# A change to a kernel

A Trainium2 kernel in Tile. Each change is traced through the code before it is run; then its result is given, and at the end why.

## The inputs

From the reference program:

~~~python
D_MODEL = 1024
BATCH = 1
SEQ = 256
DEPTH = 2
GRID_W = 64
CTX_LEN = 256
N_MIXERS = 2
N_A = (DEPTH + 1) // 2
N_B = DEPTH // 2
MLA_HEADS = 8
QK_NOPE = 128
QK_ROPE = 64
V_DIM = 128
QK_DIM = QK_NOPE + QK_ROPE
Q_LORA = 384
KV_LORA = 256
ROPE_THETA = 10000.0
Q_BLOCK = 128
GM_CHUNK = 128
GM_GROUPS = 8
GM_HALF = 2 * D_MODEL
GM_GROUP_DIM = GM_HALF // GM_GROUPS
FFN_HIDDEN = 4 * D_MODEL
N_MOD = 6
EPS = 1e-6
REL_BUCKETS = 32
REL_MAX_EXACT = 16
REL_MAX_DIST = 128
ATTN_HEADS = 8
GLA_HEADS = 4
GLA_DK = 64
GLA_DV = 128
GLA_RANK = 16
GLA_TAU = 16.0
GLA_CHUNK = 64
SWA_HEADS = ATTN_HEADS
SWA_KV_HEADS = 2
SWA_DH = 64
SWA_WINDOW = 128
MOBA_HEADS = ATTN_HEADS
MOBA_KV_HEADS = 2
MOBA_DH = 128
MOBA_BLOCK = 256
MOBA_TOPK = 3
MOBA_Q_CHUNK = 32
A_WIDTH = GLA_HEADS * GLA_DV
B_WIDTH = SWA_HEADS * SWA_DH
C_WIDTH = MOBA_HEADS * MOBA_DH
EVEN_WIDTH = A_WIDTH + B_WIDTH
EVEN_COLS = 2832
ODD_SPLITS = (C_WIDTH, MOBA_KV_HEADS * MOBA_DH, MOBA_KV_HEADS * MOBA_DH, C_WIDTH)
def setup_inputs(seed=0):
    out = dict(first_inputs(seed))
    for name, value in second_inputs(seed + 1).items():
        if name != "x":
            out[name + "_2"] = value
    return out
def setup_inputs(seed=0):
    import zlib
    import numpy as np
    out = dict(_drawn_inputs(seed))
    spreads = {}
    factors = {'ctx': 2.887,
     'norm_mix_g': 2.79,
     'mla_q_a_norm': 8.0,
     'mla_kv_a_norm': 8.0,
     'mla_q_norm': 8.0,
     'mla_k_norm': 8.0,
     'gm_ln_g': 4.91,
     'gm_ln_b': 8.0,
     'gm_bs': 4.926,
     'norm_gain_2': 3.822,
     'final_gain_2': 2.902,
     'rel_bias_2': 3.108,
     'gla_b_up_2': 3.451,
     'gla_norm_gain_2': 8.0,
     'swa_sinks_2': 8.0}
    for name, (base, spread) in spreads.items():
        noise = np.random.default_rng([zlib.crc32(name.encode()), seed]).standard_normal(out[name].shape)
        drawn = base * np.exp(spread * noise) if base else spread * noise
        out[name] = __import__('jax').numpy.asarray(drawn.astype(out[name].dtype))
    for name, factor in factors.items():
        out[name] = (out[name] * factor).astype(out[name].dtype)
    return out
~~~

## The kernel

This version passes the check below. Parts that the changes do not touch are left out, as marked.

~~~python
import math
from contextlib import ExitStack
import numpy as np
import concourse.bass as bass
import concourse.tile as tile
from concourse import mybir
from concourse._compat import with_exitstack
from concourse.masks import make_identity
F32 = mybir.dt.float32
F32R = mybir.dt.float32r
I32 = mybir.dt.int32
BF16 = mybir.dt.bfloat16
AF = mybir.ActivationFunctionType
ALU = mybir.AluOpType
AX = mybir.AxisListType
PSUM = bass.MemoryType.PSUM
DRAM = bass.MemoryType.DRAM
P = 128
D = 1024
S = 256
EPS = 1e-6
SLOT = 1024
N_RAW = 5
N_SPLIT = 6
AHEAD = 3
NB = 384
RS_MAGIC = -551520641.0
RS_A, RS_B, RS_C, RS_M = -2.668206250168118, 3.2009214969751634, -6.9879606582847655, 0.14064561923549743
class Stream:
    def __init__(self, nc, raw, hi, lo):
        self.nc, self.raw, self.hi, self.lo = nc, raw, hi, lo
        self.items = []
        self.n_dma = 0
        self.n_prep = 0
        self.parts = {}
        self.raws = {}
        self.order = []
        self.n_get = 0
        self.dma_limit = 1 << 30
        self.ahead = AHEAD
    def weight(self, ap, a, b):
        self.items.append(("w", ap, a, b))
        self.order.append(len(self.items) - 1)
    def action(self, ap, a, b, fn):
        self.items.append(("a", ap, a, b, fn))
    def raw_item(self, ap, a, b, fn):
        self.items.append(("a", ap, a, b, fn))
    def _dma(self):
        i = self.n_dma
        if i >= len(self.items):
            raise IndexError
        it = self.items[i]
        t = self.raw.tile([P, SLOT], F32, name="raw", tag="raw")
        v = t[:, :it[2] * it[3]].rearrange("p (a b) -> p a b", a=it[2])
        self.nc.sync.dma_start(out=v, in_=it[1])
        self.raws[i] = (t, v)
        self.n_dma += 1
    def _prep(self):
# ... lines 59 to 64 left out
        if it[0] == "w":
            hi = self.hi.tile([P, SLOT], F32R, name="whi", tag="whi")
            lo = self.lo.tile([P, SLOT], F32R, name="wlo", tag="wlo")
# ... lines 68 to 76 left out
    def start(self):
        while self.n_dma < min(len(self.items), self.dma_limit, N_RAW):
            self._dma()
    def upto(self, i):
        while self.n_prep <= min(i, len(self.items) - 1):
            self._prep()
    def get(self, held=0):
        w = self.n_get
        self.n_get += 1
        i = self.order[w]
        first = self.order[w - held]
        last = min(w + self.ahead, len(self.order) - 1, w - held + N_SPLIT - 1)
        self.upto(i)
        self.upto(min(self.order[last], self.dma_limit - 1))
        return self.parts.pop(i)
@with_exitstack
def fused_kernel(ctx: ExitStack, tc: tile.TileContext, a, out):
    nc = tc.nc
    pe, act, dve, pool = nc.tensor, nc.scalar, nc.vector, nc.gpsimd
    const = ctx.enter_context(tc.tile_pool(name="const", bufs=1))
    keep = ctx.enter_context(tc.tile_pool(name="keep", bufs=1))
    rawp = ctx.enter_context(tc.tile_pool(name="rawp", bufs=N_RAW))
    hip = ctx.enter_context(tc.tile_pool(name="hip", bufs=N_SPLIT))
    lop = ctx.enter_context(tc.tile_pool(name="lop", bufs=N_SPLIT))
    sm = ctx.enter_context(tc.tile_pool(name="sm", bufs=2))
    accp = ctx.enter_context(tc.tile_pool(name="accp", bufs=3, space=PSUM))
    wkp = ctx.enter_context(tc.tile_pool(name="wkp", bufs=4, space=PSUM))
    stp = ctx.enter_context(tc.tile_pool(name="stp", bufs=1, space=PSUM))
    dram = ctx.enter_context(tc.tile_pool(name="dram", bufs=1, space=DRAM))
    def acc():
        return accp.tile([P, 512], F32, name="acc", tag="acc")
    def wk():
        return wkp.tile([P, 512], F32, name="wk", tag="wk")
    def small(n, name, dt=F32):
        return sm.tile([P, n], dt, name=name, tag=name)
    def mm(o, l, r, start, stop_):
        pe.matmul(o, l, r, start=start, stop=stop_)
    def mm3(o, l, r, start, stop_):
        mm(o, l[0], r[0], start, False)
        mm(o, l[0], r[1], False, False)
        mm(o, l[1], r[0], False, stop_)
    def split(src, hi, lo):
        act.activation(out=hi, in_=src, func=AF.Copy)
        dve.tensor_tensor(out=lo, in0=src, in1=hi.bitcast(F32), op=ALU.subtract)
    def stt(o, i0, sc, i1, op0, op1, **kw):
        dve.scalar_tensor_tensor(out=o, in0=i0, scalar=sc, in1=i1, op0=op0, op1=op1, **kw)
    def tt(o, i0, i1, op):
        dve.tensor_tensor(out=o, in0=i0, in1=i1, op=op)
    def ts(o, i, s1, s2, op0, op1):
        dve.tensor_scalar(out=o, in0=i, scalar1=s1, scalar2=s2, op0=op0, op1=op1)
    def ts1(o, i, s1, op0):
        dve.tensor_scalar(out=o, in0=i, scalar1=s1, scalar2=None, op0=op0)
    def rsqrt(o, ss, n, inv, mul=1.0, pool_=None):
        pool_ = pool_ or sm
        v = pool_.tile([P, n], F32, name="rv", tag=f"rv{n > 16}")
        t = pool_.tile([P, n], F32, name="rt", tag=f"rt{n > 16}")
        y = pool_.tile([P, n], I32, name="ry", tag=f"ry{n > 16}")
# ... lines 134 to 137 left out
        def w():
            if n == 1:
                stt(t, yf, v, yf, ALU.mult, ALU.mult)
            else:
                tt(t, yf, yf, ALU.mult)
                tt(t, t, v, ALU.mult)
# ... lines 144 to 148 left out
    def rsqrt_pool(o, ss, n, inv, mul=1.0):
        def op(o_, i, s1, s2=None, op0=ALU.add, op1=None):
            if s2 is None:
                pool.tensor_scalar(out=o_, in0=i, scalar1=s1, scalar2=None, op0=op0)
            else:
                pool.tensor_scalar(out=o_, in0=i, scalar1=s1, scalar2=s2, op0=op0, op1=op1)
        def mul_(o_, i, j):
            pool.tensor_tensor(out=o_, in0=i, in1=j, op=ALU.mult)
# ... lines 157 to 172 left out
    def gained_split(o, g, hi, lo):
        act.activation(out=hi, in_=o, func=AF.Copy, scale=g)
        stt(lo, o, g, hi.bitcast(F32), ALU.mult, ALU.subtract)
    def square_sum(src, dst):
        j = sm.tile([P, D], BF16, name="junk", tag="junk", bufs=1)
        n = src.shape[-1]
        act.activation(out=j[:, :n], in_=src, func=AF.Square, accum_out=dst)
    cc = const.tile([P, 8, 32], F32, name="cc")
    pool.memset(cc, 0.0)
    craw = const.tile([P, 2, 8], F32, name="craw")
# ... lines 183 to 185 left out
    ident = const.tile([P, P], F32, name="ident")
    make_identity(nc, ident)
    ones = const.tile([P, P], F32, name="ones")
    pool.memset(ones, 1.0)
    sel = const.tile([P, 2], F32, name="sel")
    dve.tensor_reduce(out=sel, in_=ident.rearrange("p (q r) -> p r q", q=4)[:, 0:2, :], axis=AX.X, op=ALU.add)
    xT = keep.tile([P, 8, S], F32, name="xT")
    VEC = [[("ada_b", 96), ("norm_mix_g", 16)],
# ... lines 194 to 197 left out
    def columns(i, pool_, eng):
        n = sum(g[1] for g in VEC[i])
        rows = pool_.tile([n, P], F32, name=f"rows{i}")
        r = 0
        for nm, cnt in VEC[i]:
# ... lines 203 to 211 left out
        def finish():
            o = wk()
            pe.transpose(o[:, 0:n], rows, ident[0:n, 0:n])
            c = const.tile([P, n], F32, name=f"vcol{i}")
            act.activation(out=c, in_=o[:, 0:n], func=AF.Copy)
            r = 0
            for nm, cnt in VEC[i]:
                col[nm] = c[:, r:r + cnt]
                r += cnt
        return finish
    st = Stream(nc, rawp, hip, lop)
    def cols(w, k0, kn, c0, cn):
        return w[k0 * P:(k0 + kn) * P, c0:c0 + cn].rearrange("(k p) n -> p k n", p=P)
# ... lines 225 to 228 left out
    def ada_mac(i, chunk, j):
        def fn(v):
            if j == 0:
                if len(ada_pending) > 1:
                    ada_drain(1)
                t = keep.tile([P, D], F32, name="adaacc", tag="adaacc", bufs=2)
                ada_acc[i, chunk] = t
                ts1(t, v[:, 0, :], cc[:, 0, 0:1], ALU.mult)
            else:
                t = ada_acc[i, chunk]
                stt(t, v[:, 0, :], cc[:, j, 0:1], t, ALU.mult, ALU.add)
            if j == 7:
                ada_pending.append((i, chunk))
        return fn
    def ada_drain(n=99):
        while ada_pending and n > 0:
            n -= 1
            i, chunk = ada_pending.pop(0)
            t = ada_acc.pop((i, chunk))
            o = wk()
            for k in range(8):
                mm(o[:, k:k + 1], t[:, k * P:(k + 1) * P], ones[:, 0:1], True, True)
            c = const.tile([P, 8], F32, name=f"mod{i}_{chunk}")
# ... lines 252 to 255 left out
    def ada_need(i, *chunks):
        while any((i, c) not in mod for c in chunks):
            if ada_pending:
                ada_drain(1)
            else:
                st.upto(st.n_prep)
    def ada_items(lst):
        r = []
        for i, chunk in lst:
            for j in range(8):
                r.append(("a", adw[i][:, j:j + 1, chunk * D:(chunk + 1) * D], 1, D, ada_mac(i, chunk, j)))
        return r
    def add(weights, extra=()):
        e = ada_items(extra)
        n, done = len(weights), 0
        for i, w in enumerate(weights):
            while done < len(e) and done * n <= i * len(e):
                st.items.append(e[done])
                done += 1
            st.weight(*w)
        for x in e[done:]:
            st.items.append(x)
    def grid(w, rows, c0, c1, kt=4, cn=256):
        return [(cols(w, k, kt, c, cn), kt, cn) for c in range(c0, c1, cn) for k in range(0, rows // P, kt)]
    add([(cols(a["mla_wkv_a"][0], k2, 2, 0, 320), 2, 320) for k2 in range(0, 8, 2)])
    add([(cols(a["mla_wq_a"][0], k2, 2, 0, 384), 2, 384) for k2 in range(0, 8, 2)])
# ... lines 282 to 289 left out
    add(w1[:4])
    st.action(a["gm_ws"][0].rearrange("g p q -> p g q"), 8, P, lambda v: gm_weights(v))
    st.action(a["gm_bs"][0:1].rearrange("o g p -> o (g p)").to_broadcast([P, D]).unsqueeze(1), 1, D, lambda v: gm_bias(v))
    add(w1[4:], [(0, 5), (1, 0)])
    add(grid(a["ffn_w2"][0], 4096, 0, D), [(1, 1)])
# ... lines 295 to 299 left out
    bscr = dram.tile([8, 2 * NB], F32, name="bscr")
    for i, off in enumerate((NB, P, 0)):
        src = bass.AP(tensor=bscr.tensor, offset=bscr.offset + off, ap=[[1, P], [2 * NB, 8], [1, P]])
        st.action(src, 8, P, lambda v, i=i: bias_tile(i, v))
    add(w1[8:], [(1, 5)])
    add(grid(a["ffn_w2"][1], 4096, 0, D))
    we, wd = a["w_in_even_2"][0], a["w_in_odd_2"][0]
    AV, AG, AD = (512, 352), (1216, 336), (864, 352)
    def nat(w, c0, cn):
        return [(cols(w, k, 2, c0, cn), 2, cn) for k in range(0, 8, 2)]
    def pair(w, c0):
        return grid(w, D, c0, c0 + 256)
    def halves(w, order):
        return [(cols(w, 2 * k, 2, c, 512), 2, 512) for c in (0, 512) for k in order]
    EV_ORDER, OD_ORDER = (2, 0, 1, 3), (0, 1, 2, 3)
    add(nat(we, *AD) + pair(we, 2064) + pair(we, 1552) + pair(we, 2320) + pair(we, 256) + pair(we, 0) + pair(we, 1808)
        + nat(we, *AV) + nat(we, *AG) + pair(we, 2576))
    add(halves(a["w_out_even_2"][0], EV_ORDER))
    add(pair(wd, 1280) + pair(wd, 1024))
    for i in range(4):
        add(pair(wd, i * 256) + pair(wd, 1536 + i * 256))
    add(halves(a["w_out_odd_2"][0], OD_ORDER))
    gm = {}
    def gm_weights(v):
        both = late.tile([P, 24, P], F32, name="mixing", tag="tables")
        wsT, gm["bias"] = both[:, 0:8], both[:, 8:24]
        gm["wsT"] = wsT
        gm["rows"] = []
# ... lines 328 to 336 left out
    def gm_bias(v):
        b = gm["bias"]
        for c in range(16):
            g = c // 2
            stt(b[:, c], gm["rows"][g // 4][:, g % 4 * P:(g % 4 + 1) * P], col["gm_ln_b"][:, c:c + 1],
                v[:, 0, g * P:(g + 1) * P], ALU.mult, ALU.add)
    def bias_tile(i, v):
        if i == 0:
            gm["btile"] = late.tile([P, 24, P], F32, name="btile", tag="tables").rearrange("p (i h) k -> p i h k", i=3)
        for h4 in range(2):
            o = wk()
            mm(o, gm["flip"], v[:, h4 * 4:h4 * 4 + 4].rearrange("p h k -> p (h k)"), True, True)
            act.activation(out=gm["btile"][:, i, h4 * 4:h4 * 4 + 4].rearrange("p h k -> p (h k)"), in_=o, func=AF.Copy)
    def bias_rows(fp):
        rel = late.tile([33, 8], F32, name="rel")
        pool.memset(rel, -1e30)
        pool.dma_start(out=rel[0:32, :], in_=a["rel_bias_2"])
        gm["flip"] = late.tile([P, P], F32, name="flip")
        pool.dma_start(out=gm["flip"], in_=a["flip"])
        for i in range(2):
            tab = fp.tile([P, 512], F32, name="relu", tag="relu")[0:33, 0:NB]
# ... lines 358 to 360 left out
            brow = fp.tile([P, 512], F32, name="sq", tag="sq")[0:8, 0:NB]
            act.activation(out=brow, in_=o[0:8, 0:NB], func=AF.Copy)
            pool.dma_start(out=bscr[:, i * NB:(i + 1) * NB], in_=brow)
    def finish_tile(k, ps, g, nstat, by_col=False):
        xk = xT[:, k, :]
        if g is not None:
            stt(xk, ps, g[:, k:k + 1], xk, ALU.mult, ALU.add)
        else:
            tt(xk, xk, ps, ALU.add)
        sq = sm.tile([P, S], F32, name="sqx", tag="sqx")
        act.activation(out=sq, in_=xk, func=AF.Square)
        if by_col:
            for t in range(2):
                mm(nstat[:, t * 8 + k:t * 8 + k + 1], sq[:, t * P:(t + 1) * P], ones[:, 0:1], True, True)
        else:
            mm(nstat[:, 0:S], ones, sq, k == 0, k == 7)
    def new_stat():
        return stp.tile([P, 512], F32, name="stat", tag="stat")
    def out_proj(kt, rhs, finish):
        for j in range(4):
            y = [acc(), acc()]
            for b in range(kt // 4):
                w = st.get()
                for i in range(2):
                    c = slice(i * P, (i + 1) * P)
                    for k in range(4):
                        kk = b * 4 + k
                        mm3(y[i][:, 0:S], (w[0][:, k, c], w[1][:, k, c]), rhs(kk), kk == 0, kk == kt - 1)
            for i in range(2):
                finish(2 * j + i, y[i][:, 0:S])
    def out_halves(order, rhs, finish):
        for j in range(2):
            y = [acc(), acc(), acc(), wk()]
            for n, kp in enumerate(order):
                w = st.get()
                for i in range(4):
                    c = slice(i * P, (i + 1) * P)
                    for k in range(2):
                        mm3(y[i][:, 0:S], (w[0][:, k, c], w[1][:, k, c]), rhs(2 * kp + k), n == 0 and k == 0,
                            n == 3 and k == 1)
            for i in range(4):
                finish(4 * j + i, y[i][:, 0:S])
    def modulated(stat, scale, shift, hT):
        rb = sm.tile([P, S], F32, name="rstd", tag="rstd", bufs=1)
        rsqrt(rb, stat[:, 0:S], S, 1.0 / D)
        for k in range(8):
            t = sm.tile([P, S], F32, name="modt", tag="modt")
            hi, lo = hT[0][:, k, :], hT[1][:, k, :]
            stt(t, xT[:, k, :], scale[:, k:k + 1], rb, ALU.mult, ALU.mult)
            act.activation(out=hi, in_=t, func=AF.Identity, bias=shift[:, k:k + 1])
            stt(lo, t, shift[:, k:k + 1], hi.bitcast(F32), ALU.add, ALU.subtract)
    def transposed_pair(rhs, bank=wk):
        ws = [st.get(), st.get(1)]
        o = bank()
        for i in range(2):
            c = slice(i * P, (i + 1) * P)
            for k in range(8):
                w = ws[k // 4]
                mm3(o[:, i * S:(i + 1) * S], (w[0][:, k % 4, c], w[1][:, k % 4, c]), (rhs[0][:, k], rhs[1][:, k]),
                    k == 0, k == 7)
        return o
    with ExitStack() as es:
        m1 = es.enter_context(tc.tile_pool(name="m1", bufs=1))
        cqT = [m1.tile([P, 3, S], F32R, name=f"cqT{i}") for i in range(2)]
        ckT = [m1.tile([P, 2, 512], F32R, name=f"ckT{i}") for i in range(2)]
        kpe = m1.tile([P, 4, 64], F32, name="kpe")
        sspe = m1.tile([P, 4], F32, name="sspe")
        rk = m1.tile([P, 4], F32, name="rk")
        rq = m1.tile([P, 2], F32, name="rq")
        rq2 = m1.tile([P, 2], F32, name="rq2")
        ropeq = [m1.tile([P, 2, 64], F32, name=f"ropeq{i}") for i in range(2)]
        qk1 = m1.tile([P, 1], F32, name="qk1")
        def rope(dst, src, tab, t, heads, rot):
            b = lambda ap, n: ap.unsqueeze(1).to_broadcast([P, heads] + n)
            g = lambda ap: ap.rearrange("p h (g f e) -> p h g f e", g=2, f=2)
            tg = tab[1][:, t, :].rearrange("p (g f e) -> p g f e", g=2, f=2)
            for f in range(2):
                tt(g(rot)[:, :, :, f], g(src)[:, :, :, 1 - f], b(tg[:, :, f], [2, 16]), ALU.mult)
            tt(dst, src, b(tab[0][:, t, :], [64]), ALU.mult)
            tt(dst, dst, rot, ALU.add)
        with ExitStack() as e0:
            m0 = e0.enter_context(tc.tile_pool(name="m0", bufs=1))
            vec = [columns(0, m0, nc.sync), columns(1, m0, pool)]
            xc = m0.tile([P, 4, D], F32, name="xc")
            adr = {}
            def ada_dma(k):
                adr[k] = m0.tile([P, 8, 2, P], F32, name="adr", tag="adr", bufs=4)
                for chunk in range(2):
                    nc.sync.dma_start(out=adr[k][:, :, chunk], in_=adw[0][:, :, chunk * D + k * P:chunk * D + (k + 1) * P])
# ... lines 450 to 453 left out
            cosn = m0.tile([P, 2, 64], F32, name="cosn")
            sinn = m0.tile([P, 2, 64], F32, name="sinn")
            gpe = m0.tile([P, 2, 64], F32, name="gpe")
            ropek = [m0.tile([P, 2, 64], F32, name=f"ropek{i}") for i in range(2)]
# ... lines 458 to 466 left out
            kva = [acc(), acc(), acc(), stp.tile([P, 512], F32, name="stat", tag="stat")]
            mcs, hcs, cps = {}, {}, {}
            cT = m0.tile([P, 8, S], F32, name="cT")
            hx = [m0.tile([P, 8, S], F32R, name=f"hx{i}") for i in range(2)]
            rr = m0.tile([P, 4], F32, name="rr")
            ss4 = m0.tile([P, 4], F32, name="ss4")
            rb = m0.tile([P, 512], F32, name="rb")
            def col_sum(k):
                w = adr.pop(k)
                o = wk()
                for j in range(8):
                    q = slice(j % 4 * 32, j % 4 * 32 + 32)
                    mm(o[q, 0:S], cc[:, j, :], w[:, j].rearrange("p c n -> p (c n)"), j < 4, j >= 4)
                if k + 4 < 8:
                    ada_dma(k + 4)
                cps[k] = o
            def col_copy(k):
                m2 = m0.tile([P, S], F32, name="m2", tag="m2", bufs=2)
                act.activation(out=m2, in_=cps[k][:, 0:S], func=AF.Copy)
                cps[k] = m2
            def col_turn(k):
                m2 = cps[k]
                o = cps[k] = wk()
                for chunk in range(2):
                    mm(o[:, chunk * 2:chunk * 2 + 2], m2[:, chunk * P:(chunk + 1) * P], sel, True, True)
            def col_end(k):
                o = cps.pop(k)
                mc = m0.tile([P, 4], F32, name="mc", tag="mc", bufs=3)
                ts1(mc[:, 0:2], o[:, 0:2], ada_b[0][:, k:k + 1], ALU.add)
                ts(mc[:, 2:4], o[:, 2:4], ada_b[0][:, 8 + k:9 + k], 1.0, ALU.add, ALU.add)
                ts1(mc[:, 2:4], mc[:, 2:4], gmix[0][:, k:k + 1], ALU.mult)
                mcs[k] = mc
            def mod_h(k):
                mc = mcs.pop(k)
                hc = [m0.tile([P, S], F32R, name=f"hc{i}", tag=f"hc{i}", bufs=2) for i in range(2)]
                dst = ((xT, (hx[0][:, k, :], hx[1][:, k, :])), (cT, hc))
                tmp = [sm.tile([P, S], F32, name="modt", tag="modt") for _ in range(2)]
                for s_, (src, _) in enumerate(dst):
                    stt(tmp[s_], src[:, k, :], mc[:, 2 + s_:3 + s_], rb[:, s_ * S:(s_ + 1) * S], ALU.mult, ALU.mult)
                for s_, (_, (hi, lo)) in enumerate(dst):
                    act.activation(out=hi, in_=tmp[s_], func=AF.Identity, bias=mc[:, s_:s_ + 1])
                for s_, (_, (hi, lo)) in enumerate(dst):
                    stt(lo, tmp[s_], mc[:, s_:s_ + 1], hi.bitcast(F32), ALU.add, ALU.subtract)
                hcs[k] = hc
            def kv_down(k, wkv, side):
                for t4 in (2 * side, 2 * side + 1):
                    tok = slice(t4 % 2 * P, (t4 % 2 + 1) * P)
                    hk = [hcs[k][i][:, tok] if side else hx[i][:, k, tok] for i in range(2)]
                    mm3(kva[t4][:, 0:320], hk, (wkv[0][:, k % 2, :], wkv[1][:, k % 2, :]), k == 0, k == 7)
            with tc.manual_schedule(engines={mybir.EngineType.PE, mybir.EngineType.DVE, mybir.EngineType.Activation}):
# ... lines 517 to 534 left out
                for t4 in range(4):
                    diag = m0.tile([P, P], F32, name="diag", tag="diag", bufs=2)
# ... lines 537 to 577 left out
            ssk = m0.tile([P, 4], F32, name="ssk")
            ckn = xc[:, :, 0:256]
            rot = m0.tile([P, 1, 64], F32, name="rot")
# ... lines 581 to 605 left out
            ssq = m0.tile([P, 2], F32, name="ssq")
# ... lines 607 to 617 left out
        m2p = es.enter_context(tc.tile_pool(name="m2p", bufs=2))
        m3p = es.enter_context(tc.tile_pool(name="m3p", bufs=1))
        qn = [m3p.tile([P, 8, S], F32R, name=f"qn{i}") for i in range(2)]
        qp = [m3p.tile([P, 4, S], F32R, name=f"qp{i}") for i in range(2)]
        rqh = m3p.tile([P, 4, 2, 2], F32, name="rqh")
        kv = {}
        def proj_q(p):
            wa, wb = st.get(), st.get(1)
            q = m2p.tile([P, 2, 2, 192], F32, name="q", tag="q")
# ... lines 627 to 636 left out
            qr = m2p.tile([P, 2, 2, 64], F32, name="qr", tag="qr", bufs=1)
            rot = m2p.tile([P, 2, 64], F32, name="rotq", tag="rotq", bufs=1)
# ... lines 639 to 654 left out
        def proj_kv(p):
            w = st.get()
            n = m2p.tile([P, 4, 2, 2, P], F32, name="kvn", tag="kvn")
# ... lines 658 to 672 left out
            kr = m2p.tile([P, 4, 2, 64], F32, name="kr", tag="kr")
# ... lines 674 to 679 left out
        def trans_k(p):
            d = kv[p]
            for i in range(2):
                d["kn", i] = m2p.tile([P, 2, 512], F32R, name=f"kn{i}", tag=f"kn{i}")
                d["kp", i] = m2p.tile([P, 512], F32R, name=f"kp{i}", tag=f"kp{i}")
# ... lines 685 to 695 left out
        def a_scores(u):
            h, t = units[u]
            d, hh = kv[h // 2], h % 2
            o = wk()
            tok = slice(t * P, (t + 1) * P)
            r = slice(hh * 64, hh * 64 + 64)
            mm3(o, (qn[0][:, h, tok], qn[1][:, h, tok]), (d["kn", 0][:, hh], d["kn", 1][:, hh]), True, False)
            mm3(o, (qp[0][r, h // 2, tok], qp[1][r, h // 2, tok]), (d["kp", 0][r], d["kp", 1][r]), False, True)
            S_ps[u] = o
        def a_softmax(u):
# ... lines 706 to 711 left out
            e = m2p.tile([P, 512], F32, name="pr", tag="pr", bufs=3)
# ... lines 713 to 717 left out
        def a_trans(u):
            e = P_sb.pop(u)
            h, t = units[u]
            o = wk()
            for j in range(4):
                pe.transpose(o[:, j * P:(j + 1) * P], e[:, j * P:(j + 1) * P], ident)
            if t == 0:
                PT[h] = m2p.tile([P, 4, S], F32, name="pT", tag="pT")
            tok = slice(t * P, (t + 1) * P)
            act.activation(out=PT[h][:, :, tok], in_=o.rearrange("p (k q) -> p k q", k=4), func=AF.Copy)
        def a_out(h):
            d, hh = kv[h // 2], h % 2
            pt = PT.pop(h)
            o = acc()
            for j in range(4):
                mm(o[:, 0:S], d["n"][:, j, hh, 1], pt[:, j], j == 0, j == 3)
            split(o[:, 0:S], qn[0][:, h], qn[1][:, h])
# ... lines 735 to 763 left out
    late = ctx.enter_context(tc.tile_pool(name="late", bufs=1))
    def new_hT():
        return [late.tile([P, 8, S], F32R, name=f"hT{i}", tag=f"hT{i}") for i in range(2)]
    def ffn(i, stat, by_col=False):
        hT = new_hT()
        ada_need(i, 3, 4)
        modulated(stat, mod[i, 4], mod[i, 3], hT)
        with ExitStack() as es:
            fp = es.enter_context(tc.tile_pool(name=f"ffn{i}", bufs=2))
            f1 = es.enter_context(tc.tile_pool(name=f"ffnh{i}", bufs=1))
            if i == 0:
                bias_rows(fp)
            hid = [f1.tile([P, 32, S], F32R, name=f"hid{j}") for j in range(2)]
            for g in range(16):
                o = transposed_pair(hT)
                r = fp.tile([P, 512], F32, name="relu", tag="relu")
                q = fp.tile([P, 512], F32, name="sq", tag="sq")
# ... lines 781 to 791 left out
    hT = new_hT()
    ada_need(1, 0, 1)
    modulated(stat, mod[1, 1], mod[1, 0], hT)
    with ExitStack() as es:
        gp = es.enter_context(tc.tile_pool(name="gp", bufs=2))
        g1 = es.enter_context(tc.tile_pool(name="g1", bufs=1))
        v = g1.tile([P, 2, 2048], F32, name="v")
        wsT, biasT = gm["wsT"], gm["bias"]
        ug = [g1.tile([P, 16, S], F32R, name=f"ug{i}") for i in range(2)]
        stats = [g1.tile([P, 4, 6], F32, name=f"stats{t}") for t in range(2)]
# ... lines 802 to 813 left out
        for t in range(2):
            mv = small(2, "mv")
            r = small(1, "rx")
            dve.bn_aggr(out=mv, in_=stats[t])
            rsqrt(r, mv[:, 1:2], 1, 1.0)
# ... lines 819 to 822 left out
        for n in range(8):
            o = transposed_pair(hT)
            u = gp.tile([P, 2, S], F32, name="u", tag="u", bufs=3)
            act.activation(out=u.rearrange("p c t -> p (c t)"), in_=o, func=AF.Gelu)
            m = acc()
            tmp = gp.tile([P, 2, S], F32, name="mixed", tag="mixed")
# ... lines 829 to 837 left out
        ada_need(1, 2)
        stat = new_stat()
        out_proj(16, lambda k: (ug[0][:, k], ug[1][:, k]), lambda k, ps: finish_tile(k, ps, mod[1, 2], stat))
    stat = ffn(1, stat, True)
    def head_scores(q, k, own_first):
        o = wk()
        if own_first:
            mm(o[:, 0:P], q[:, P:S], k[:, P:S], True, True)
            mm(o[:, P:S], q[:, P:S], k[:, 0:P], True, True)
        else:
            mm(o[:, 0:S], q[:, P:S], k, True, True)
        mm(o[:, S:NB], q[:, 0:P], k[:, 0:P], True, True)
        return o
    def head_softmax(o, h, own_first, scale, pool_, sink=None):
        s = pool_.tile([P, NB], F32, name="hs", tag="hs", bufs=3)
        i0 = 1 if own_first else 0
        two = lambda ap: ap.rearrange("p (i k) -> p i k", i=2)
        stt(two(s[:, 0:S]), two(o[:, 0:S]), scale[:, 1:2], gm["btile"][:, i0:i0 + 2, h], ALU.mult, ALU.add)
        stt(s[:, S:NB], o[:, S:NB], scale[:, 0:1], gm["btile"][:, 1, h], ALU.mult, ALU.add)
        nm = small(2, "nm2")
        su = small(2, "su2")
        rng = (slice(S, NB), slice(0, S))
        for t in range(2):
            dve.tensor_reduce(out=nm[:, t:t + 1], in_=s[:, rng[t]], axis=AX.X, op=ALU.max, negate=True)
        if sink is not None:
            ts1(nm, nm, sink[1], ALU.min)
        for t in range(2):
            act.activation(out=s[:, rng[t]], in_=s[:, rng[t]], func=AF.Exp, bias=nm[:, t:t + 1],
                           accum_out=su[:, t:t + 1])
        if sink is not None:
            es_ = small(2, "es2")
            act.activation(out=es_, in_=nm, func=AF.Exp, bias=sink[0])
            tt(su, su, es_, ALU.add)
        dve.reciprocal(out=su, in_=su)
        for t in range(2):
            ts1(s[:, rng[t]], s[:, rng[t]], su[:, t:t + 1], ALU.mult)
        return s
    def head_trans(s, own_first, pool_):
        o = wk()
        for j, src in enumerate((2, 1, 0) if own_first else (2, 0, 1)):
            pe.transpose(o[:, j * P:(j + 1) * P], s[:, src * P:(src + 1) * P], ident)
        pt = pool_.tile([P, NB], F32, name="hpt", tag="hpt", bufs=3)
        act.activation(out=pt, in_=o[:, 0:NB], func=AF.Copy)
        return pt
    def head_out(o, v0, v1, pt):
        mm(o, v0, pt[:, 0:S], True, False)
        mm(o[:, P:S], v1, pt[:, S:NB], False, True)
    def gained(gain):
        hT = new_hT()
        for k in range(8):
            t = sm.tile([P, S], F32, name="modt", tag="modt")
            ts1(t, xT[:, k, :], gain[:, k:k + 1], ALU.mult)
            split(t, hT[0][:, k, :], hT[1][:, k, :])
        return hT
    def factors(stat, pool_, scale):
        s_ = small(2, "ssx")
        rc, rs, rh = [pool_.tile([P, 2], F32, name=n) for n in ("rc", "rs", "rh")]
        dve.tensor_reduce(out=s_, in_=stat[:, 0:16].rearrange("p (t k) -> p t k", t=2), axis=AX.X, op=ALU.add)
        rsqrt(rc, s_, 2, 1.0 / D)
        ts1(rs, rc, scale, ALU.mult)
        ts1(rh, rc, 0.5, ALU.mult)
        return rc, rs, rh
    def along(rc, pool_):
        o = wk()
        for t in range(2):
            diag = pool_.tile([P, P], F32, name=f"diag{t}")
            ts1(diag, ident, rc[:, t:t + 1], ALU.mult)
            mm(o[:, t * P:(t + 1) * P], ones, diag, True, True)
        rb = [pool_.tile([P, S], F32, name=f"rb{i}") for i in range(2)]
        for i in range(2):
            act.activation(out=rb[i], in_=o[:, 0:S], func=AF.Copy, scale=(1.0, 0.5)[i])
        return [r.unsqueeze(1).to_broadcast([P, 2, S]) for r in rb]
    def natural(hT, cn, kb, evac):
        ws_ = [st.get(i) for i in range(8 // kb)]
        ps = [acc(), acc()]
        for t in range(2):
            tok = slice(t * P, (t + 1) * P)
            for kk in range(8):
                w = ws_[kk // kb]
                mm3(ps[t][:, 0:cn], (hT[0][:, kk, tok], hT[1][:, kk, tok]), (w[0][:, kk % kb], w[1][:, kk % kb]),
                    kk == 0, kk == 7)
            evac(t, ps[t])
    def gate_pair(hT, g, rbh, pool_):
        o = transposed_pair(hT, acc)
        x = pool_.tile([P, 2, S], F32, name="halfx", tag="halfx", bufs=1)
        tt(x, o.rearrange("p (h t) -> p h t", h=2), rbh, ALU.mult)
        act.activation(out=g, in_=x, func=AF.Tanh)
        stt(g, g, 1.0, x, ALU.add, ALU.mult)
    with ExitStack() as es:
        ep = es.enter_context(tc.tile_pool(name="ep", bufs=1))
        e2 = es.enter_context(tc.tile_pool(name="e2", bufs=2))
        U = ep.tile([P, P], F32, name="U")
        V = ep.tile([P, P], F32, name="V")
        M = ep.tile([P, P], F32, name="M")
# ... lines 932 to 934 left out
        wup = ep.tile([17, 256], F32, name="wup")
        pool.dma_start(out=wup[0:16, :], in_=a["gla_w_up_2"][0])
        pool.dma_start(out=wup[16:17, :], in_=a["gla_b_up_2"])
        sink = ep.tile([P, 8], F32, name="sink")
        pool.dma_start(out=sink, in_=a["swa_sinks_2"].to_broadcast([P, 8]))
        nsink = ep.tile([P, 8], F32, name="nsink")
        ts1(nsink, sink, -1.0, ALU.mult)
        adT = ep.tile([32, S], F32, name="adT")
        pool.memset(adT, 1.0)
        attT = [ep.tile([P, 4, P], F32, name=f"attT{i}") for i in range(2)]
        for par in range(2):
            pool.memset(attT[par], 0.0)
        cT = [ep.tile([P, 8, S], F32R, name=f"cT{i}") for i in range(2)]
        rc, rs, rh = factors(stat, ep, 0.125)
        hT = gained(g2[0])
        av = ep.tile([P, 2, 512], F32, name="av")
        adn = ep.tile([P, 2, 16], F32, name="adn")
        ag = ep.tile([P, 2, 512], F32, name="ag")
        kn = ep.tile([P, 2, 256], F32, name="knat")
        kbv = ep.tile([P, 2, 256], F32, name="kbv")
        def ev(dst, lo_, src):
            def fn(t, ps):
                act.activation(out=dst[:, t, lo_:lo_ + src.stop - src.start], in_=ps[:, src], func=AF.Copy,
                               scale=rc[:, t:t + 1])
            return fn
        def ev_gate(lo_, src):
            def fn(t, ps):
                g = ag[:, t, lo_:lo_ + src.stop - src.start]
                act.activation(out=g, in_=ps[:, src], func=AF.Tanh, scale=rh[:, t:t + 1])
                stt(g, g, 1.0, ps[:, src], ALU.add, ALU.mult)
            return fn
        def ev_ad(t, ps):
            ev(adn, 0, slice(160, 176))(t, ps)
            ev(av, 352, slice(0, 160))(t, ps)
            ev_gate(0, slice(176, 352))(t, ps)
        natural(hT, 352, 2, ev_ad)
        rb2, rbh = along(rc, ep)
        o = wk()
        for t in range(2):
# ... lines 974 to 978 left out
        la = ep.tile([P, 3, 256], F32, name="la", tag="la")[:, 0:2]
        laf = la.rearrange("p t d -> p (t d)")
        kd = ep.tile([P, 2, 256], F32, name="kd")
        kdf = kd.rearrange("p t d -> p (t d)")
        z2 = kdf
        act.activation(out=z2, in_=z, func=AF.Abs)
        act.activation(out=z2, in_=z2, func=AF.Exp, scale=-1.0)
        act.activation(out=z2, in_=z2, func=AF.Ln, bias=1.0)
        stt(laf, z, 0.0, z2, ALU.min, ALU.subtract)
        natural(hT, 256, 4, ev(kbv, 0, slice(0, 256)))
        bqT = ep.tile([P, 4, S], F32, name="bqT")
        bgT = ep.tile([P, 4, S], F32, name="bgT")
        def queries(i):
            o = transposed_pair(hT, acc)
            act.activation(out=bqT[:, 2 * i:2 * i + 2].rearrange("p h t -> p (h t)"), in_=o, func=AF.Copy)
        queries(0)
        kdup = ep.tile([P, 2, 2, P], F32, name="kdup", tag="kdup")
        bkT = ep.tile([P, 2, S], F32, name="bkT")
# ... lines 997 to 1005 left out
        bv = kbv[:, :, 128:256]
        ops = {}
        def head(h):
            r = slice((h % 2) * 64, (h % 2) * 64 + 64)
            s_ = head_scores(bqT[r, h // 2, :], bkT[r, h // 4, :], False)
            s_ = head_softmax(s_, h, False, rs, e2, (sink[:, h:h + 1], nsink[:, h:h + 1]))
            pt = head_trans(s_, False, e2)
            if h % 2 == 0:
                ops[h // 2] = wk()
            o = ops[h // 2]
            g = h // 4
            head_out(o[r, 0:S], bv[:, 0, g * 64:(g + 1) * 64], bv[:, 1, g * 64:(g + 1) * 64], pt)
            if h % 2 == 1:
                tmp = sm.tile([P, S], F32, name="modt", tag="modt")
                tt(tmp, o[:, 0:S], bgT[:, h // 2, :], ALU.mult)
                split(tmp, cT[0][:, 4 + h // 2], cT[1][:, 4 + h // 2])
        gate_pair(hT, bgT[:, 0:2], rbh, e2)
        head(0)
# ... lines 1024 to 1030 left out
        eb = ep.tile([P, 2, S], F32, name="eb")
        ebr = ep.tile([P, 2, S], F32, name="ebr")
        enb = ep.tile([P, 512], F32, name="enb")
        act.activation(out=eb.rearrange("p k t -> p (k t)"), in_=bT, func=AF.Exp)
        act.activation(out=enb, in_=bT, func=AF.Exp, scale=-1.0)
        act.activation(out=kdf, in_=dif, func=AF.Exp)
        tt(ebr, eb, rb2, ALU.mult)
        natural(hT, 256, 4, ev(kn, 0, slice(0, 256)))
        head(1)
# ... lines 1040 to 1044 left out
        ke = ep.tile([P, 2, S], F32, name="ke", tag="kdup")
        tt(ke.rearrange("p k t -> p (k t)"), kT, enb, ALU.mult)
        qe = ebr
        o = transposed_pair(hT, acc)
        stt(qe.rearrange("p k t -> p (k t)"), o, 0.125, ebr.rearrange("p k t -> p (k t)"), ALU.mult, ALU.mult)
        head(2)
# ... lines 1051 to 1059 left out
        queries(1)
        head(3)
# ... lines 1062 to 1070 left out
        stt_ = ep.tile([P, 3, 256], F32, name="state", tag="la").rearrange("p n (r e) -> p n r e", r=2)
# ... lines 1072 to 1078 left out
        natural(hT, 336, 2, ev_gate(176, slice(0, 336)))
        head(4)
        oa = ep.tile([P, 2, 4, P], F32, name="oa")
        ra = ep.tile([P, 8], F32, name="ra")
        for par in range(2):
            r = slice(par * 64, par * 64 + 64)
            o = wk()
            for pr in range(2):
                h = pr * 2 + par
                for t in range(2):
                    c = slice((pr * 2 + t) * P, (pr * 2 + t + 1) * P)
                    vh = av[:, t, h * P:(h + 1) * P]
                    for n in (2 * t, 2 * t + 1):
                        cr = slice((n % 2) * 64, (n % 2) * 64 + 64)
                        mm(o[cr, c], attT[par][:, pr * 2 + t, cr], vh, True, n == 0)
                        if n > 0:
                            mm(o[cr, c], qe[r, pr, n * 64:(n + 1) * 64], stt_[r, n - 1, pr, :], False, True)
            ssa = small(4, "ssa")
            for i in range(4):
                square_sum(o[:, i * P:(i + 1) * P], ssa[:, i:i + 1])
# ... lines 1099 to 1108 left out
        gate_pair(hT, bgT[:, 2:4], rbh, e2)
        head(5)
# ... lines 1111 to 1117 left out
        head(6)
        head(7)
        stat = new_stat()
        out_halves(EV_ORDER, lambda k: (cT[0][:, k], cT[1][:, k]), lambda k, ps: finish_tile(k, ps, None, stat, True))
    with ExitStack() as es:
        op_ = es.enter_context(tc.tile_pool(name="op", bufs=1))
        o2 = es.enter_context(tc.tile_pool(name="o2", bufs=2))
        rc, rs, rh = factors(stat, op_, 128.0 ** -0.5)
        hT = gained(g2[1])
        cv = op_.tile([P, 2, 256], F32, name="cv")
        ckT2 = op_.tile([P, 2, S], F32, name="ckT2")
        cqT2 = op_.tile([P, 8, S], F32, name="cqT2")
        cgT = op_.tile([P, 8, S], F32, name="cgT")
        cT = [op_.tile([P, 8, S], F32R, name=f"dT{i}") for i in range(2)]
        def head(h):
            s_ = head_scores(cqT2[:, h, :], ckT2[:, h // 4, :], True)
            s_ = head_softmax(s_, h, True, rs, o2)
            pt = head_trans(s_, True, o2)
            o = wk()
            g = h // 4
            head_out(o[:, 0:S], cv[:, 0, g * P:(g + 1) * P], cv[:, 1, g * P:(g + 1) * P], pt)
            tmp = sm.tile([P, S], F32, name="modt", tag="modt")
            tt(tmp, o[:, 0:S], cgT[:, h, :], ALU.mult)
            split(tmp, cT[0][:, h], cT[1][:, h])
        def ev_cv(t, ps):
            act.activation(out=cv[:, t, :], in_=ps[:, 0:256], func=AF.Copy, scale=rc[:, t:t + 1])
        natural(hT, 256, 4, ev_cv)
        rb2, rbh = along(rc, op_)
        o = transposed_pair(hT, acc)
        tt(ckT2, o.rearrange("p (h t) -> p h t", h=2), rb2, ALU.mult)
        for i in range(4):
            o = transposed_pair(hT, acc)
            act.activation(out=cqT2[:, 2 * i:2 * i + 2].rearrange("p h t -> p (h t)"), in_=o, func=AF.Copy)
            if i:
                head(2 * i - 1)
            gate_pair(hT, cgT[:, 2 * i:2 * i + 2], rbh, o2)
            head(2 * i)
        head(7)
        fg = col["final_gain_2"]
        xn = {}
        stat = new_stat()
        def last(k, ps):
            xk = xT[:, k, :]
            tt(xk, xk, ps, ALU.add)
            sq = sm.tile([P, S], F32, name="sqx", tag="sqx")
            act.activation(out=sq, in_=xk, func=AF.Square)
            xg = sm.tile([P, S], F32, name="modt", tag="modt")
# ... lines 1165 to 1172 left out
        outn = op_.tile([P, 2, D], F32, name="outn")
        out_halves(OD_ORDER, lambda k: (cT[0][:, k], cT[1][:, k]), last)
        rf = factors(stat, op_, 1.0)[0]
        for n in range(2):
# ... lines 1177 to 1184 left out
def _tables():
    f = np.float32
    pos = np.arange(S)
    inv = (10000.0 ** (-np.arange(0, 32, 2, dtype=f) / f(32))).astype(f)
    ar = (pos // 64).astype(f)[:, None] * inv[None, :]
    ac = (pos % 64).astype(f)[:, None] * inv[None, :]
    ang = np.concatenate([ar, ar, ac, ac], axis=-1)
    d = 255 - np.arange(384)
# ... lines 1193 to 1196 left out
    for i in range(2):
        ok = (d >= 0) & ((d < 128) | (i == 0))
        tab[np.where(ok, bucket, 32), i * 384 + np.arange(384)] = 1.0
    s, t = np.arange(128)[:, None], np.arange(128)[None, :]
    same = s // 64 == t // 64
    tri = np.stack([(same & (s <= t)) / 16.0, (same & (s > t)) / 16.0, (same & (s <= t)) * 1.0]).astype(f)
    return {"cos": np.cos(ang).astype(f), "sin": np.sin(ang).astype(f), "buckets": tab, "tri": tri, "flip": np.ascontiguousarray(np.eye(128, dtype=f)[::-1])}
_INS = ['x', 'c', 'ctx', 'c_ctx', 'ada_w', 'ada_b', 'norm_mix_g', 'norm_ffn_g', 'mla_wq_a', 'mla_q_a_norm', 'mla_wq_b',
        'mla_wkv_a', 'mla_kv_a_norm', 'mla_wkv_b', 'mla_q_norm', 'mla_k_norm', 'mla_wo', 'gm_w_in', 'gm_ln_g',
# ... lines 1206 to 1208 left out
_OUTS = [((1, 256, 1024), 'float32')]
def kernel(**inputs):
    import concourse.bacc as _bacc
    from concourse.bass_utils import run_bass_kernel_spmd as _run
    nc = _bacc.Bacc("TRN2", target_bir_lowering=False, num_devices=1)
    arrays, args = {}, {}
    given = {name: np.ascontiguousarray(inputs[name]) for name in _INS}
    given.update(_tables())
    for name, v in given.items():
        arrays[f"in_{name}_dram"] = v
        args[name] = nc.dram_tensor(f"in_{name}_dram", v.shape, mybir.dt.from_np(v.dtype), kind="ExternalInput").ap()
    out = nc.dram_tensor("out_0_dram", _OUTS[0][0], F32, kind="ExternalOutput").ap()
# ... lines 1221 to 1225 left out
~~~

## The check

Each version is built for the chip and then run in the instruction-level simulator with its race detector on. The run must end, and the outputs must be finite and agree with the reference within bounds. A version can fail by a data race, a semaphore race, a deadlock, NaN or inf, wrong values, a read of memory that it has not written, or a refusal by the build. The simulator fills memory that was never written with NaN and refuses most reads of bytes that still belong to an earlier tile. Tile gives a tile its slot at its first write; tiles of one tag take their slots in the order in which the code first writes them, while other ready work may be reordered; a deadlock over slots is found when the kernel is built.

## Change 1, to the kernel above

~~~diff
--- before.py
+++ after.py
@@ -861,12 +861,13 @@
             dve.tensor_reduce(out=nm[:, t:t + 1], in_=s[:, rng[t]], axis=AX.X, op=ALU.max, negate=True)
         if sink is not None:
             ts1(nm, nm, sink[1], ALU.min)
+        if sink is not None:
+            es_ = small(2, "es2")
+            act.activation(out=es_, in_=nm, func=AF.Exp, bias=sink[0])
         for t in range(2):
             act.activation(out=s[:, rng[t]], in_=s[:, rng[t]], func=AF.Exp, bias=nm[:, t:t + 1],
                            accum_out=su[:, t:t + 1])
         if sink is not None:
-            es_ = small(2, "es2")
-            act.activation(out=es_, in_=nm, func=AF.Exp, bias=sink[0])
             tt(su, su, es_, ALU.add)
         dve.reciprocal(out=su, in_=su)
         for t in range(2):
@@ -882,6 +883,17 @@
     def head_out(o, v0, v1, pt):
         mm(o, v0, pt[:, 0:S], True, False)
         mm(o[:, P:S], v1, pt[:, S:NB], False, True)
+    def pipeline(first, second):
+        held = {}
+        def step(h):
+            if h > 0:
+                pt = held.pop(h - 1)
+                pt = second[0](pt)
+            if h < 8:
+                held[h] = first(h)
+            if h > 0:
+                second[1](h - 1, pt)
+        return step
     def gained(gain):
         hT = new_hT()
         for k in range(8):
@@ -1005,22 +1017,24 @@
         act.activation(out=bkT.rearrange("p g t -> p (g t)"), in_=o, func=AF.Copy)
         bv = kbv[:, :, 128:256]
         ops = {}
-        def head(h):
+        def head_a(h):
             r = slice((h % 2) * 64, (h % 2) * 64 + 64)
             s_ = head_scores(bqT[r, h // 2, :], bkT[r, h // 4, :], False)
-            s_ = head_softmax(s_, h, False, rs, e2, (sink[:, h:h + 1], nsink[:, h:h + 1]))
-            pt = head_trans(s_, False, e2)
+            return head_softmax(s_, h, False, rs, e2, (sink[:, h:h + 1], nsink[:, h:h + 1]))
+        def head_b(h, pt):
             if h % 2 == 0:
-                ops[h // 2] = wk()
+                ops[h // 2] = new_stat()
             o = ops[h // 2]
+            r = slice((h % 2) * 64, (h % 2) * 64 + 64)
             g = h // 4
             head_out(o[r, 0:S], bv[:, 0, g * 64:(g + 1) * 64], bv[:, 1, g * 64:(g + 1) * 64], pt)
             if h % 2 == 1:
                 tmp = sm.tile([P, S], F32, name="modt", tag="modt")
                 tt(tmp, o[:, 0:S], bgT[:, h // 2, :], ALU.mult)
                 split(tmp, cT[0][:, 4 + h // 2], cT[1][:, 4 + h // 2])
+        step = pipeline(head_a, (lambda s_: head_trans(s_, False, e2), head_b))
+        step(0)
         gate_pair(hT, bgT[:, 0:2], rbh, e2)
-        head(0)
         bT = wk()
         for dt_ in range(2):
             for t in range(2):
@@ -1035,8 +1049,8 @@
         act.activation(out=enb, in_=bT, func=AF.Exp, scale=-1.0)
         act.activation(out=kdf, in_=dif, func=AF.Exp)
         tt(ebr, eb, rb2, ALU.mult)
+        step(1)
         natural(hT, 256, 4, ev(kn, 0, slice(0, 256)))
-        head(1)
         tt(kdf, kdf, kn.rearrange("p t d -> p (t d)"), ALU.mult)
         kT = wk()
         for dt_ in range(2):
@@ -1045,9 +1059,9 @@
         ke = ep.tile([P, 2, S], F32, name="ke", tag="kdup")
         tt(ke.rearrange("p k t -> p (k t)"), kT, enb, ALU.mult)
         qe = ebr
+        step(2)
         o = transposed_pair(hT, acc)
         stt(qe.rearrange("p k t -> p (k t)"), o, 0.125, ebr.rearrange("p k t -> p (k t)"), ALU.mult, ALU.mult)
-        head(2)
         for par in range(2):
             r = slice(par * 64, par * 64 + 64)
             o = wk()
@@ -1057,8 +1071,9 @@
                     mm(o[:, c:c + P], ke[r, pr, t * P:(t + 1) * P], qe[r, pr, t * P:(t + 1) * P], True, True)
             dve.copy_predicated(out=attT[par], mask=M.bitcast(I32).unsqueeze(1).to_broadcast([P, 4, P]),
                                 data=o.rearrange("p (i t) -> p i t", i=4))
+        step(3)
         queries(1)
-        head(3)
+        step(4)
         natural(hT, 352, 2, ev(av, 0, slice(0, 352)))
         kvps = [wk(), wk()]
         for n in range(3):
@@ -1076,8 +1091,9 @@
                 c = (pr * 2 + n // 2) * P
                 stt(stt_[:, n, pr, :], stt_[:, n - 1, pr, :], eb[:, pr, n * 64 + 63:n * 64 + 64],
                     kvps[n % 2][:, c:c + P], ALU.mult, ALU.add)
+        step(5)
         natural(hT, 336, 2, ev_gate(176, slice(0, 336)))
-        head(4)
+        step(6)
         oa = ep.tile([P, 2, 4, P], F32, name="oa")
         ra = ep.tile([P, 8], F32, name="ra")
         for par in range(2):
@@ -1107,7 +1123,7 @@
                     stt(oa[:, t, h, :], o[:, i * P:(i + 1) * P], rp[:, i:i + 1], ag[:, t, h * P:(h + 1) * P],
                         ALU.mult, ALU.mult)
         gate_pair(hT, bgT[:, 2:4], rbh, e2)
-        head(5)
+        step(7)
         glag = col["gla_norm_gain_2"]
         for t in range(2):
             o = wk()
@@ -1115,8 +1131,7 @@
                 pe.transpose(o[:, h * P:(h + 1) * P], oa[:, t, h, :], ident)
             tok = slice(t * P, (t + 1) * P)
             gained_split(o.rearrange("p (k q) -> p k q", k=4), glag, cT[0][:, 0:4, tok], cT[1][:, 0:4, tok])
-        head(6)
-        head(7)
+        step(8)
         stat = new_stat()
         out_halves(EV_ORDER, lambda k: (cT[0][:, k], cT[1][:, k]), lambda k, ps: finish_tile(k, ps, None, stat, True))
     with ExitStack() as es:
@@ -1129,16 +1144,17 @@
         cqT2 = op_.tile([P, 8, S], F32, name="cqT2")
         cgT = op_.tile([P, 8, S], F32, name="cgT")
         cT = [op_.tile([P, 8, S], F32R, name=f"dT{i}") for i in range(2)]
-        def head(h):
+        def head_a(h):
             s_ = head_scores(cqT2[:, h, :], ckT2[:, h // 4, :], True)
-            s_ = head_softmax(s_, h, True, rs, o2)
-            pt = head_trans(s_, True, o2)
+            return head_softmax(s_, h, True, rs, o2)
+        def head_b(h, pt):
             o = wk()
             g = h // 4
             head_out(o[:, 0:S], cv[:, 0, g * P:(g + 1) * P], cv[:, 1, g * P:(g + 1) * P], pt)
             tmp = sm.tile([P, S], F32, name="modt", tag="modt")
             tt(tmp, o[:, 0:S], cgT[:, h, :], ALU.mult)
             split(tmp, cT[0][:, h], cT[1][:, h])
+        step = pipeline(head_a, (lambda s_: head_trans(s_, True, o2), head_b))
         def ev_cv(t, ps):
             act.activation(out=cv[:, t, :], in_=ps[:, 0:256], func=AF.Copy, scale=rc[:, t:t + 1])
         natural(hT, 256, 4, ev_cv)
@@ -1148,11 +1164,10 @@
         for i in range(4):
             o = transposed_pair(hT, acc)
             act.activation(out=cqT2[:, 2 * i:2 * i + 2].rearrange("p h t -> p (h t)"), in_=o, func=AF.Copy)
-            if i:
-                head(2 * i - 1)
+            step(2 * i)
             gate_pair(hT, cgT[:, 2 * i:2 * i + 2], rbh, o2)
-            head(2 * i)
-        head(7)
+            step(2 * i + 1)
+        step(8)
         fg = col["final_gain_2"]
         xn = {}
         stat = new_stat()
~~~

### Trace

1. The diff, hunk by hunk.
 - `head_softmax`: `es_` and its Exp move ahead of the two row Exps. Touches `nm`, tag `es2`, `su`.
 - New `pipeline`: `step(h)` transposes head h-1, then runs `first(h)`, then `second[1](h - 1, pt)`. Touches only the dict `held`.
 - Even block: `head` becomes `head_a`/`head_b`, and `ops` moves from `wk()` to `new_stat()` (tag `stat`, one bank). `step(0)` goes before the first `gate_pair`.
 - Even calls: `step(1)` before `natural` into `kn`; `step(2)` before the q `transposed_pair`; `step(3)` before `queries(1)`, `step(4)` after it; `step(5)` after the state loop; `step(6)` after the `natural` into `ag`; `step(7)` after the second `gate_pair`; `step(8)` before `new_stat()`.
 - Odd block: the same split, with `step(2 * i)` before `gate_pair`, `step(2 * i + 1)` after it and `step(8)` after the loop.

2. The softmax move. `nm` is last written by `ts1(nm, nm, sink[1], ALU.min)`, which stays ahead of the moved Exp. `es_` is read only by `tt(su, su, es_, ALU.add)`, which stays behind both row Exps that write `su` through `accum_out`. All operands are SBUF, with a `[P, 1]` bias. The function is the same Exp on the same engine, so this hunk only reorders independent work.

3. Dict use in `pipeline`. Trip h=0: no pop, `held[0]` set. Trip h=4: pop 3, transpose, `held[4]` set, `head_b(3)`. Trip h=8: pop 7, no `first`, `head_b(7)`. Calls 0 to 8 each occur once in both blocks, so no key is missing. Tag `hs` has 3 buffers; at most head h-1 (being transposed) and head h (being made) are alive. `hpt` also has 3, with one alive. `nm2`, `su2`, `es2` are finished inside one softmax. These close.

4. The `stat` bank. Pools `accp` 3, `wkp` 4 and `stp` 1 make 8 banks, unchanged. Does `new_stat()` for `ops[0]` meet a live user? The preceding `stat` from `ffn(1, stat, True)` is read by `factors(stat, ep, 0.125)`, before any step, and not afterwards in the block. `ops[0]` is first written in `head_b(0)` (step 1) and last read by `tt(tmp, o[:, 0:S], ...)` in `head_b(1)` (step 2). `ops[1]` spans steps 3 and 4, `ops[2]` steps 5 and 6, `ops[3]` steps 7 and 8, and only then comes the block's final `new_stat()`. Each holder's last read is traced before the next one's first write, so the single slot can be handed on without a cycle. Holding it across other code takes nothing from `wkp`.

5. Accumulation in that bank. Head parity picks rows 0–63 or 64–127, which are two separate quadrants each. `head_out` opens with start over columns 0:256 and then adds at `o[:, P:S]`. By the Trainium skill's PSUM page a first matmul clears only the bank's bits in the quadrants it writes, so the odd head's start leaves the even head's half alone even though they now lie a step apart. This is sound.

6. Sources of `head_a`. `bqT[r, h // 2, :]`: `queries(0)` supplies slots 0 and 1 (heads 0–3), and `queries(1)` supplies slots 2 and 3. `head_a(3)` runs in step 3 and needs slot 1; `head_a(4)` runs in step 4, after `queries(1)`, and needs slot 2. `bkT` is written by the ACT Copy before the definitions. `bv` is a view of `kbv`, filled by `natural` earlier. `sink` and `nsink` come from the setup. These reads are covered.

7. Sources of `head_b`, which trails by one step. Its odd heads read `bgT[:, h // 2, :]`. The question is which `gate_pair` fills each slot before the read.
 - Head 1, in step 2, reads slot 0. `gate_pair(hT, bgT[:, 0:2], rbh, e2)` stands after `step(0)`, ahead of step 2. Covered.
 - Head 3, in step 4, reads slot 1. Covered by the same call.
 - Head 5 belongs to `second[1](h - 1, pt)` with h = 6, hence step 6. It reads `bgT[:, 2, :]`, as 5 // 2 = 2.
 - Head 7, in step 8, reads slot 3.
 The writer of slots 2 and 3 is `gate_pair(hT, bgT[:, 2:4], rbh, e2)`, which stands after the `oa` loop, just before `step(7)`. `step(6)` stands before that loop. So `head_b(5)` is traced before the writer of its gate.

8. Could anything else supply slot 2? `bgT` is `ep.tile([P, 4, S], F32, name="bgT")`, with its own tag in a pool of one buffer. Every printed writer is a `gate_pair` into 0:2 or 2:4, and there is no memset. In the old code `head(5)` came after the 2:4 `gate_pair`, and `head(4)`, being even, did not touch `bgT`. The change moves head 5's consumer to the other side of the writer. Tile tracks dependencies from traced accesses, so an earlier-traced read followed by a later-traced write becomes write-after-read: the gate is made to wait for the read, never the reverse. No reordering rescues it. The 256 floats per partition of slot 2 are unwritten by this tile when VectorE executes `tt(tmp, o[:, 0:S], bgT[:, h // 2, :], ALU.mult)`. They are either fresh NaN bytes or bytes of an earlier pool's tile, since the `ep` pool follows the closed `gp`, `g1` and ffn pools.

9. Stream order. No `step` calls `st.get()`, so the `natural`, `transposed_pair` and `gate_pair` calls consume weights in the unchanged sequence. The `kvps`, `bT` and `kT` banks are consumed by printed lines around their uses, partly left out; nothing printed shows five `wkp` tiles held at once.

10. Odd block, same test. Step 2i runs `head_b(2i-1)`, reading `cgT` slot 2i-1, filled by the previous trip's `gate_pair`: for i=1, slot 1 from trip 0; for i=3, slot 5 from trip 2. Step 2i+1 runs `head_b(2i)` after this trip's gate. `head_a(2i+1)` reads `cqT2` slot 2i+1, filled at the top of the trip. Step 8 reads slot 7 from trip 3. This block is correct.

11. Weighing. The bank move, the dict and the odd block all close. One fault is certain on every schedule: `step(6)` makes head 5 multiply by `bgT[:, 2, :]` before its only writer. NaN in the output would be the downstream form, but the read itself comes first. The forecast is a failure on reading memory that this tile never wrote.

Verdict before the run: it reads memory that it has not written, or goes out of bounds (chance of passing: 3 in 100).

### Result

The version read memory that it had not written, or went out of bounds.

~~~text
RuntimeError: Attempt to read data for sbuf tensor bgT_8780 (id: 1284) accessed memory that's potentially conflicting with
  - hid1_6379 (line 776, id: 979)
~~~

## Trying a fix

Steps 7 and 8 found this fault: `bgT_8780` (id 1284) is slot 2, and `hid1_6379` (line 776, id 979) is the FFN tile whose bytes it meets. The repair must supply slots 2:4 before `step(6)`; moving the gate keeps every `step` in place.

~~~diff
--- before.py
+++ after.py
@@ -1094,4 +1094,5 @@
         step(5)
         natural(hT, 336, 2, ev_gate(176, slice(0, 336)))
+        gate_pair(hT, bgT[:, 2:4], rbh, e2)
         step(6)
         oa = ep.tile([P, 2, 4, P], F32, name="oa")
@@ -1123,5 +1124,4 @@
                     stt(oa[:, t, h, :], o[:, i * P:(i + 1) * P], rp[:, i:i + 1], ag[:, t, h * P:(h + 1) * P],
                         ALU.mult, ALU.mult)
-        gate_pair(hT, bgT[:, 2:4], rbh, e2)
         step(7)
         glag = col["gla_norm_gain_2"]
~~~

The gate's writes now precede the head 5 and head 7 reads. No `st.get()` lies between its old and new places, so `pair(we, 2576)` still follows `nat(we, *AG)`. It takes one `acc` bank after `natural`, whose two are evacuated, and `halfx` is free again. The remaining risk is a bank or slot cycle in left-out lines, or a second fault that the first hid; neither seems likely, so a pass is expected. Chance of passing: 91 in 100.

The patched version passed the check.

The pass confirms the moved gate and shows that the `stat` bank and the odd block hold with it; the patched version was not run on a chip. It cures the fault. "is slot 2" misreads the message, which names the whole tile; the slot comes from the code. `step(6)` needs slot 2 alone, not "slots 2:4". "No `st.get()`" spans left-out lines. The gate no longer separates `step(6)` from `step(7)`; `step(6)` could instead follow the old gate.

## Why change 1 failed

Tile orders accesses as they are traced, so a write traced after a read waits for that read. The rule against reading bytes that still belong to an earlier tile comes from the check; the order comes from the code. In the original kernel `head(5)` follows the 2:4 `gate_pair`.

A chip would be harmed as well (not run): by the code's order, the product for heads 4 and 5 would use stale bytes as its gate.

The trace in hindsight. Steps 7 and 8 decided it, and both hold. The failing result settles step 8's either/or: the bytes were "bytes of an earlier pool's tile", not fresh NaN. Step 9's remark on `wkp` tiles rests partly on left-out lines. The first run stopped at the read of `bgT` and so tested nothing of the odd block in step 10; the patched version keeps that block, the `stat` bank and the dict as the change made them, and passes with them.

To carry over. When a loop of heads is pipelined so that the second half trails by one step, find for each delayed head the traced line that writes the slot it reads and check that it stands before the read, and when a producer is moved, check that the weight stream still delivers in the order in which the code takes the weights.
